# A change to a kernel

A Trainium2 kernel in Tile for eight cores. Each change is traced through the code before it is run; then its result is given, and at the end why.

## The inputs

From the reference program:

~~~python
D_MODEL = 1024
BATCH = 1
SEQ = 256
DEPTH = 2
N_A_LAYERS = DEPTH // 2
N_B_LAYERS = DEPTH - N_A_LAYERS
HG_HEADS = 8
HG_DK = D_MODEL // HG_HEADS
HG_DV = D_MODEL // HG_HEADS
HG_KEY = HG_HEADS * HG_DK
HG_VAL = HG_HEADS * HG_DV
HG_CHUNK = 64
ATT_HEADS = 8
ATT_HD = D_MODEL // ATT_HEADS
ATT_SCALE = ATT_HD ** -0.5
MOBA_BLOCK = 256
MOBA_TOPK = 3
Q_CHUNK = 16
NUM_BUCKETS = 32
MAX_DISTANCE = 1024
N_GROUPS = 4
EXPERTS_PER_GROUP = 8
N_EXPERTS = N_GROUPS * EXPERTS_PER_GROUP
EXPERT_TOPK = 2
EXPERT_FF = D_MODEL // 2
ROW_BLOCK = 128
EPS = 1e-6
kernel_name = 'hgrn2_moba_yoco_hmoe'
_drawn_inputs = setup_float32
def setup_float32(seed: int = 0) -> dict:
    key = jax.random.key(0)
    ks = jax.random.split(key, 24)
    def nrm(k, shape, scale):
        return jax.random.normal(k, shape, jnp.float32) * scale
    res = (2.0 * DEPTH) ** -0.5
    return {
        'x': nrm(ks[0], (BATCH, SEQ, D_MODEL), 1.0),
        'mix_norm': 1.0 + nrm(ks[1], (DEPTH, D_MODEL), 0.05),
        'ffn_norm': 1.0 + nrm(ks[2], (DEPTH, D_MODEL), 0.05),
        'hg_w_in': nrm(ks[3], (N_A_LAYERS, D_MODEL, 2 * HG_KEY + 2 * HG_VAL), D_MODEL ** -0.5),
        'hg_lb': nrm(ks[4], (N_A_LAYERS + 1, HG_KEY), 0.5),
        'hg_o_norm': 1.0 + nrm(ks[5], (N_A_LAYERS, HG_DV), 0.05),
        'hg_w_out': nrm(ks[6], (N_A_LAYERS, HG_VAL, D_MODEL), HG_VAL ** -0.5 * res),
        'kv_norm': 1.0 + nrm(ks[7], (D_MODEL,), 0.05),
        'w_kv': nrm(ks[8], (D_MODEL, 2 * ATT_HEADS * ATT_HD), D_MODEL ** -0.5),
        'k_norm': 1.0 + nrm(ks[9], (ATT_HD,), 0.05),
        'att_w_q': nrm(ks[10], (N_B_LAYERS, D_MODEL, ATT_HEADS * ATT_HD), D_MODEL ** -0.5),
        'q_norm': 1.0 + nrm(ks[11], (N_B_LAYERS, ATT_HD), 0.05),
        'att_w_o': nrm(ks[12], (N_B_LAYERS, ATT_HEADS * ATT_HD, D_MODEL), (ATT_HEADS * ATT_HD) ** -0.5 * res),
        'rel_bias': nrm(ks[13], (NUM_BUCKETS, ATT_HEADS), 0.5),
        'moe_w_group': nrm(ks[14], (DEPTH, D_MODEL, N_GROUPS), D_MODEL ** -0.5),
        'moe_b_group': nrm(ks[15], (DEPTH, N_GROUPS), 0.01),
        'moe_w_expert': nrm(ks[16], (DEPTH, D_MODEL, N_EXPERTS), D_MODEL ** -0.5),
        'moe_b_expert': nrm(ks[17], (DEPTH, N_EXPERTS), 0.01),
        'moe_w_in': nrm(ks[18], (DEPTH, N_EXPERTS, D_MODEL, 2 * EXPERT_FF), D_MODEL ** -0.5),
        'moe_w_out': nrm(ks[19], (DEPTH, N_EXPERTS, EXPERT_FF, D_MODEL), EXPERT_FF ** -0.5 * res),
    }
def setup_float32(seed=0):
    import zlib
    import numpy as np
    out = dict(_drawn_inputs(seed))
    spreads = {}
    factors = {'kv_norm': 4.582,
     'k_norm': 8.0,
     'q_norm': 5.829,
     'moe_b_group': 6.703,
     'moe_b_expert': 5.332}
    for name, (base, spread) in spreads.items():
        noise = np.random.default_rng([zlib.crc32(name.encode()), seed]).standard_normal(out[name].shape)
        drawn = base * np.exp(spread * noise) if base else spread * noise
        out[name] = __import__('jax').numpy.asarray(drawn.astype(out[name].dtype))
    for name, factor in factors.items():
        out[name] = (out[name] * factor).astype(out[name].dtype)
    return out
def setup_inputs():
    return {k: jnp.asarray(v).astype(jnp.bfloat16) for k, v in setup_float32(0).items()}
~~~

## The kernel

This version passes the check below. Parts that the changes do not touch are left out, as marked.

~~~python
import numpy as np
import ml_dtypes
import concourse.bass as bass
from concourse import mybir
BF = mybir.dt.bfloat16
F32 = mybir.dt.float32
FR = mybir.dt.float32r
F16 = mybir.dt.float16
ALL = ("core_a", "core_b", "hbm")
RG = [list(range(8))]
AF = mybir.ActivationFunctionType
ALU = mybir.AluOpType
AX = mybir.AxisListType
EPS = 1e-6
FMIN = 0.004
NS = 48
BSTART = [0, 1, 2, 3, 4, 5, 6, 7, 8, 9, 10, 11, 12, 13, 14, 15, 16, 21, 27, 35, 46, 59, 77, 99, 128, 166, 216]
def input_shard_spec():
    return {
        "hg_lb": (None, ALL),
        "hg_w_out": (None, ALL, None),
        "att_w_q": (None, None, ALL),
        "att_w_o": (None, ALL, None),
        "rel_bias": (None, ALL),
        "moe_w_in": (None, ALL, None, None),
        "moe_w_out": (None, ALL, None, None),
    }
def _consts():
    p = np.arange(128)
    parts = {}
# ... lines 31 to 42 left out
    return np.concatenate(list(parts.values()), 1).astype(ml_dtypes.bfloat16), pos
def _bias_onehot():
    o = np.zeros((33, 384), np.float32)
    for i in range(384):
        d = 255 - i
        if d < 0:
            o[32, i] = -1e30
        else:
            b = max(k for k in range(27) if BSTART[k] <= d)
            o[b, i] = 1.0
    return o.astype(ml_dtypes.bfloat16)
def kernel(tc, ins, outs):
    nc = tc.nc
    V, S, G, T, SP = nc.vector, nc.scalar, nc.gpsimd, nc.tensor, nc.sync
# ... lines 57 to 61 left out
    with ExitStack() as es:
        cp = es.enter_context(tc.sbuf_pool(name="cp", bufs=1))
        wp = es.enter_context(tc.sbuf_pool(name="wp", bufs=1))
        sb = es.enter_context(tc.sbuf_pool(name="sb", bufs=1))
        dr = es.enter_context(tc.tile_pool(name="dr", bufs=1, space=bass.MemoryType.DRAM))
# ... lines 67 to 69 left out
        def psf(name):
            return pp.tile([128, 512], F32, name=name, tag="ps")
        def psb(name):
            return pp.tile([128, 1024], BF, name=name, tag="ps")
        def act6():
            i = mybir.InstLoadActFuncSet(name=nc.get_next_instruction_name(), act_func_set_id=6, engine=mybir.EngineType.Activation)
            return S.add_instruction(i)
        def order(x, y):
            tc.add_manual_dep(x.ins, y.ins.name, mybir.DependencyInfo(mybir.DependencyClass.NoSync, mybir.DependencyReason.SCHED_ONLY), reason="order")
        def after(x, y):
            tc.add_manual_dep(x.ins, y.ins.name, mybir.DependencyInfo(mybir.DependencyClass.Sync, mybir.DependencyReason.DATA), reason="order")
        ncst = cnp.shape[1]
        cst = cp.tile([128, ncst], BF, name="cst")
        xa = [sb.tile([128, 1024], BF, name=f"xa{a}", tag=f"p{a}") for a in range(2)]
        xsrc = ins["x"][0].rearrange("(a p) d -> p a d", a=2)
        nvm = sb.tile([8, 128], BF, name="nvm")
        SP.dma_start(out=xa[0][:], in_=xsrc[:, 0])
        S.dma_start(out=xa[1][:], in_=xsrc[:, 1])
        S.dma_start(out=cst[:, 0:128], in_=cdram[:, 0:128])
        S.dma_start(out=nvm[:], in_=ins["mix_norm"][0].rearrange("(j p) -> j p", p=128))
        pid = nc.sync.partition_id()
        vpid = nc.vector.partition_id()
        ld6 = act6()
        nva = sb.tile([3, 128], BF, name="nva", tag="sq")
        G.dma_start(out=nva[0:2], in_=ins["hg_lb"][:, :])
        G.dma_start(out=nva[2:3], in_=ins["hg_o_norm"][:, :])
        nv = sb.tile([34, 128], BF, name="nv")
        G.dma_start(out=nv[8:24], in_=ins["ffn_norm"].rearrange("l (j p) -> (l j) p", p=128))
        G.dma_start(out=nv[0:8], in_=ins["mix_norm"][1].rearrange("(j p) -> j p", p=128))
        G.dma_start(out=nv[24:32], in_=ins["kv_norm"].rearrange("(j p) -> j p", p=128))
        G.dma_start(out=nv[32:33], in_=ins["q_norm"][:, :])
        G.dma_start(out=nv[33:34], in_=ins["k_norm"].rearrange("(l c) -> l c", l=1))
        win = sb.tile([128, 8, 4, 128], BF, name="win", tag="win")
        wsrc = ins["hg_w_in"][0].rearrange("(j p) (s c) -> p j s c", j=8, s=4)
        for s_ in (1, 3, 0, 2):
            SP.dma_start(out=win[:, :, s_], in_=wsrc[:, :, s_, bass.ds(pid * 128, 128)])
        wsrcb = cp.tile([128, 512], BF, name="wsrcb")
        V.memset(wsrcb[:], 1.0)
        wps = pw.tile([128, 512], F32, name="wps")
        def warm(n, inst, dst=None):
            for k in range(n):
                m = T.matmul((dst or wps)[:], wsrcb[:, 0:128], wsrcb[:], start=True, stop=True)
                if k == 0 and inst is not None:
                    after(m, inst)
        warm(11, None)
        mset = {}
        for name, val in (("o1024", 1.0 / 1024), ("o128", 1.0 / 128), ("ones", 1.0)):
            mset[name] = cp.tile([128, 128], BF, name=name)
            V.memset(mset[name][:], val)
        def C(name, n=None):
            if name in mset:
                return mset[name][:, 0:n or 128]
            o, w = cpos[name]
            return cst[:, o:o + (n or w)]
        wi, wo = {}, {}
        NSLOT = 15
        WINDOW = 4
        flight = []
        def stream(dst, src, gate=None):
            d = SP.dma_start(out=dst, in_=src)
            if len(flight) >= WINDOW + 2:
                after(d, flight[-WINDOW])
            if flight:
                order(d, flight[-1])
            if gate is not None:
                after(d, gate)
            flight.append(d)
        def wchunk(i, name):
            return wp.tile([128, 4, 1024], BF, name=name, tag=f"w{i % NSLOT}")
        def expert_pieces(l):
            for e in range(4):
                i = (l * 4 + e) * 3
                src = ins["moe_w_in"][l, e].rearrange("(j p) f -> p j f", j=8)
                wi[l, e] = []
                for c in range(2):
                    t = wchunk(i + c, f"wi{l}{e}{c}")
                    wi[l, e].append(t)
                    for h in range(4):
                        yield t[:, h], src[:, 4 * c + h]
                t = wchunk(i + 2, f"wo{l}{e}")
                wo[l, e] = t
                src = ins["moe_w_out"][l, e].rearrange("(f p) d -> p f d", p=128)
                for h in range(4):
                    yield t[:, h], src[:, h]
        pieces = [expert_pieces(0), expert_pieces(1)]
        def pump(l, n, gate=None):
            for _ in range(n):
                p = next(pieces[l], None)
                if p is not None:
                    stream(*p, gate=gate)
                    gate = None
        whob = sb.tile([128, 1024], BF, name="whob", tag="b4a")
        stream(whob[:], ins["hg_w_out"][0])
        stream(cst[:, 128:], cdram[:, 128:])
        wao = cp.tile([128, 1024], BF, name="wao")
        with nc.allow_non_contiguous_dma(reason="small vectors"):
            xo = sb.tile([32, 1024], BF, name="xo", tag="hrow")
            for a in range(2):
                stream(xo[a * 16:(a + 1) * 16], ins["x"][0, bass.ds(pid * 16 + a * 128, 16), :])
        pump(0, 48)
        nmp = psb("nmp")
        T.transpose(nmp[:, 0:8], nvm[:], C("ident", 8)[0:8])
        nmT = cp.tile([128, 8], F32, name="nmT")
        V.tensor_copy(nmT[:], nmp[:, 0:8])
        onesf = cp.tile([128, 1], F32, name="onesf")
        V.memset(onesf[:], 1.0)
        idf = cp.tile([128, 128], F32, name="idf")
        G.tensor_copy(idf[:], C("ident"))
        epst = cp.tile([128, 1], F32, name="epst")
        V.memset(epst[:], EPS)
        def rsqrt(dst, src, tmp, scale=1.0):
            S.activation(tmp, src, AF.Ln, bias=epst[0:tmp.shape[0]], scale=scale)
            S.activation(dst, tmp, AF.Exp, scale=-0.5)
        ss = sb.tile([128, 2], F32, name="ss")
        junk = sb.tile([128, 1024], BF, name="junk", tag="f0")
        hT0 = sb.tile([128, 8, 256], F16, name="hT0", tag="b4c")
        idh = cp.tile([128, 128], F16, name="idh")
        G.tensor_copy(idh[:], C("ident"))
        rs0 = sb.tile([128, 2], F32, name="rs0")
        xn = sb.tile([128, 2, 1024], F16, name="xn", tag="b4b")
        rr = sb.tile([128, 2], F32, name="rr")
        for a in range(2):
            S.activation(junk[:], xa[a][:], AF.Square, accum_out=ss[:, a:a + 1])
            rsqrt(rr[:, a:a + 1], ss[:, a:a + 1], rs0[:, a:a + 1], 1.0 / 1024)
            V.tensor_scalar(xn[:, a], xa[a][:], rr[:, a:a + 1], None, ALU.mult)
            for h in range(2):
                pt = pp.tile([128, 512], F16, name=f"xt{a}{h}", tag="ps")
                ptv = pt[:].rearrange("p (j t) -> p j t", j=4)
                js = slice(4 * h, 4 * h + 4)
                for j in range(4):
                    lastT = T.transpose(ptv[:, j], xn[:, a, (4 * h + j) * 128:(4 * h + j + 1) * 128], idh[:])
                if h == 0:
                    V.tensor_tensor(hT0[:, js, a * 128:(a + 1) * 128], ptv, nmT[:, js].unsqueeze(2).to_broadcast([128, 4, 128]), ALU.mult)
                else:
                    for j in range(4):
                        S.activation(hT0[:, 4 + j, a * 128:(a + 1) * 128], ptv[:, j], AF.Copy, scale=nmT[:, 4 + j:5 + j])
        lvp = psb("lvp")
        lastT = T.transpose(lvp[:, 0:3], nva[:], C("ident", 3)[0:3])
        lvT = cp.tile([128, 3], F32, name="lvT")
        V.tensor_copy(lvT[:], lvp[:, 0:3])
        warm(4, lastT)
        fp = psf("fp")
        fg = psf("fg")
# ... lines 213 to 216 left out
        for a in range(2):
            for j in range(8):
                lqv = T.matmul(qv[:, 256 + a * 128:384 + a * 128], hT0[:, j, a * 128:(a + 1) * 128], win[:, j, 2], start=j == 0, stop=j == 7)
        nvp = psb("nvp")
        nvx = T.transpose(nvp[:, 0:34], nv[:], C("ident", 34)[0:34])
        after(nvx, lqv)
        nvT = cp.tile([128, 34], F32, name="nvT")
        V.tensor_copy(nvT[:], nvp[:, 0:34])
        ffn = [nvT[:, 8 + 8 * l:16 + 8 * l] for l in range(2)]
        mxn, kvn = nvT[:, 0:8], nvT[:, 24:32]
        with nc.allow_non_contiguous_dma(reason="small vectors"):
            wrb, rb = [], []
            def router_loads(l):
                t = cp.tile([128, 8, 36], BF, name=f"wrb{l}")
                G.dma_start(out=t[:, :, 0:4], in_=ins["moe_w_group"][l].rearrange("(j p) e -> p j e", j=8))
                G.dma_start(out=t[:, :, 4:36], in_=ins["moe_w_expert"][l].rearrange("(j p) e -> p j e", j=8))
                wrb.append(t)
                t = cp.tile([32, 36], BF, name=f"rb{l}")
                G.dma_start(out=t[:, 0:4], in_=ins["moe_b_group"][l:l + 1].to_broadcast([32, 4]))
                G.dma_start(out=t[:, 4:36], in_=ins["moe_b_expert"][l:l + 1].to_broadcast([32, 32]))
                rb.append(t)
            router_loads(0)
        lbd = cp.tile([128, 4], F32, name="lbd")
        V.tensor_tensor(lbd[:, 0:1], lvT[:, 1:2], lvT[:, 0:1], ALU.subtract)
        S.activation(lbd[:, 1:2], lbd[:, 0:1], AF.Exp)
        lbr = cp.tile([128, 4], F32, name="lbr")
# ... lines 243 to 247 left out
        kD = sb.tile([128, 16, 256], FR, name="kD", tag="win")
        G.memset(kD[:, 0:4, 64:128].bitcast(F32), 0.0)
        G.memset(kD[:, 8:12, 192:256].bitcast(F32), 0.0)
        ef = sb.tile([128, 2, 256], F32, name="ef", tag="e2k")
        u = sb.tile([128, 2, 256], F32, name="u", tag="f1")
        lf = sb.tile([128, 256], F32, name="lf", tag="t1a")
        kk = sb.tile([128, 256], F32, name="kk", tag="t1b")
# ... lines 255 to 261 left out
        bb = sb.tile([128, 16, 16], F32, name="bb")
        V.tensor_tensor_scan(bb[:].rearrange("p i r -> p (i r)"), onesf[:].to_broadcast([128, 256]), lf[:], 0.0, ALU.mult, ALU.add)
        bl = sb.tile([128, 16, 16], F32, name="bl", tag="t1a")
        V.tensor_tensor(bl[:], bb[:], bb[:, :, 7:8].to_broadcast([128, 16, 16]), ALU.subtract)
        dd = sb.tile([128, 16, 16], F32, name="dd", tag="dd")
        V.tensor_tensor(dd[:], bb[:, :, 7:8].to_broadcast([128, 16, 16]), bb[:, :, 7].unsqueeze(1).to_broadcast([128, 16, 16]), ALU.subtract)
        V.tensor_scalar(dd[:], dd[:], 0.0, None, ALU.min)
        eqk = sb.tile([128, 2, 256], F32, name="eqk", tag="f0")
        D = sb.tile([128, 16, 16], F32, name="D", tag="D")
# ... lines 271 to 277 left out
        qs = sb.tile([128, 256], FR, name="qs", tag="qs")
        vv = sb.tile([128, 256], FR, name="vv", tag="vv")
# ... lines 280 to 284 left out
        for g, eng in ((0, V), (2, G), (1, V), (3, V)):
# ... lines 286 to 291 left out
            if g == 2:
                kdg = kdv
            if g == 1:
                qsi = V.scalar_tensor_tensor(qs[:], qv[:, 0:256], float(128.0 ** -0.5), eqk[:, 1], ALU.mult, ALU.mult)
                order(qsi, kdv)
            if g == 3:
                order(kdv, qsi)
        gon = sb.tile([128, 256], F32, name="gon", tag="gon")
        gi = V.scalar_tensor_tensor(gon[:], fg[:, 256:512], lvT[:, 2:3], u[:, 1], ALU.mult, ALU.mult)
        order(gi, kdv)
        who = sb.tile([128, 1024], FR, name="who", tag="b4b")
        wi_ = G.tensor_copy(who[:], whob[:])
        order(wi_, kdg)
        sc_ = G.tensor_scalar(nvT[:, 32:33], nvT[:, 32:33], float(128.0 ** -0.5), None, ALU.mult)
        order(sc_, kdg)
        with nc.allow_non_contiguous_dma(reason="small vectors"):
            relb = cp.tile([33, 1], BF, name="relb")
            m_ = G.memset(relb[:], 1.0)
            d_ = G.dma_start(out=relb[0:32], in_=ins["rel_bias"][:, :])
            order(m_, kdg)
            boh = cp.tile([33, 384], BF, name="boh")
            order(d_, kdg)
            d_ = G.dma_start(out=boh[:], in_=ohdram[:, :])
            order(d_, kdg)
            router_loads(1)
        wr = []
        for l in range(2):
            t = cp.tile([128, 8, 36], F32, name=f"wr{l}")
            w_ = G.tensor_tensor(t[:], wrb[l][:], ffn[l].unsqueeze(2).to_broadcast([128, 8, 36]), ALU.mult)
            order(w_, kdg)
            wr.append(t)
        sc = psf("sc")
        for I in range(16):
# ... lines 325 to 327 left out
        xres = cp.tile([128, 8, 32], F32, name="xres0", tag="xr0")
        pt = psb("xot")
        ptv = pt[:, 0:256].rearrange("p (j t) -> p j t", j=8)
        for j in range(8):
            T.transpose(ptv[:, j], xo[:, j * 128:(j + 1) * 128], C("ident", 32)[0:32])
        V.tensor_copy(xres[:], ptv)
        sT = sb.tile([128, 384], FR, name="sT")
        V.tensor_tensor(sT[:, 0:256], sc[:, 0:256], C("cmask"), ALU.mult)
        V.tensor_tensor(sT[:, 256:384], sc[:, 256:384], C("cmask", 128), ALU.mult)
        oT = psf("oT")
        T.matmul(oT[:, 0:256], vv[:, 0:128], sT[:, 0:256], start=True, stop=False)
        T.matmul(oT[:, 128:256], vv[:, 128:256], sT[:, 256:384], start=False, stop=True)
        osq = sb.tile([128, 256], BF, name="osq", tag="sq")
        S.activation(osq[:], oT[:, 0:256], AF.Square)
# ... lines 342 to 344 left out
        orr = sb.tile([128, 2], F32, name="orr")
        rsqrt(orr[:], om[:, 0:2], rs0[:])
        og = sb.tile([128, 256], FR, name="og", tag="og")
        V.tensor_tensor(og[:], oT[:, 0:256], gon[:], ALU.mult)
        def part_tiles(tag):
            return [sb.tile([128, 2, 512], F16, name=f"p{tag}{h}", tag=f"p{h}") for h in range(2)]
        def project_out(ogT, w, scl, tag):
            part = part_tiles(tag)
            for h in range(2):
                for a in range(2):
                    ps = psf(f"po{a}{h}")
                    lt = T.matmul(ps[:], ogT[:, a * 128:(a + 1) * 128], w[:, h * 512:(h + 1) * 512], start=True, stop=True)
                    if a == 0:
                        S.activation(part[h][:, a], ps[:], AF.Copy, scale=scl[:, a:a + 1])
                    else:
                        pv_ = V.tensor_scalar(part[h][:, a], ps[:], scl[:, a:a + 1], None, ALU.mult)
            if tag == "a":
                pump(1, 9, pv_)
            warm(10, lt)
            return part, lt
        def a2a_rows(part, tag):
            rcv = [sb.tile([128, 2, 512], F16, name=f"rcv{tag}{h}", tag=f"r{h}") for h in range(2)]
            with tc.collective(replica_groups=RG, shared_outs=[r[:] for r in rcv], sems=2, stream="s") as cc:
                incs = [cc.remote_dma_broadcast_einops(rcv[h][:], part[h][:], remote_sem=cc.sems[h], rearrange="R (S q) a c -> S (R q) a c") for h in range(2)]
                for h in range(2):
                    cc.wait_inc(cc.sems[h], incs[h], acquire=[rcv[h][:]])
            return rcv
        def a2a_sum(part, xold, tag):
            rcv = a2a_rows(part, tag)
            ps = psf(f"as{tag}")
            psv = ps[:, 0:256].rearrange("p (j t) -> p j t", j=8)
            xnew = cp.tile([128, 8, 32], F32, name=f"xres{tag}", tag="xr" + ("0" if tag[0] == "m" else "1"))
            for j in range(8):
                for a in range(2):
                    T.matmul(psv[:, j, a * 16:(a + 1) * 16], rcv[j // 4][:, a, (j % 4) * 128:(j % 4 + 1) * 128], C("sel", 16), start=True, stop=True)
            V.tensor_tensor(xnew[:], xold[:], psv, ALU.add)
            return xnew
        def rstd_T(x, tag):
            sq = sb.tile([128, 256], BF, name=f"sq{tag}", tag="sq")
            S.activation(sq[:], x[:].rearrange("p j t -> p (j t)"), AF.Square)
            ps = psf(f"ms{tag}")
            for j in range(8):
                lt = T.matmul(ps[:, 0:32], C("o1024"), sq[:, j * 32:(j + 1) * 32], start=j == 0, stop=j == 7)
            if tag == "a":
                warm(14, lt)
            r = sb.tile([128, 32], F32, name=f"rs{tag}", tag="rst")
            rsqrt(r[:], ps[:, 0:32], r[:])
            return r[:].unsqueeze(1).to_broadcast([128, 8, 32])
        fps = [pf.tile([128, 512], F32, name="fps"), wps]
        Sm = cp.tile([128, 8, 64], BF, name="Sm")
        Sw = cp.tile([128, 8, 64], BF, name="Sw")
# ... lines 396 to 398 left out
        for e in range(4):
            ac4.append(cp.tile([128, 4, NS], BF, name=f"ac{e}"))
        yT = []
        for pr in range(2):
            yT.append(cp.tile([128, 8, 128], BF, name=f"yT{pr}"))
            order(G.memset(yT[pr][:], 0.0), kdg)
        def moe(l, x, xrp=None):
            r = rstd_T(x, f"m{l}")
            xnf = sb.tile([128, 8, 32], F32, name=f"xnf{l}", tag="xnf")
# ... lines 408 to 411 left out
            hT = sb.tile([128, 8, 32], BF, name=f"hT{l}", tag="hTb")
            V.tensor_tensor(hT[:], xnf[:], ffn[l].unsqueeze(2).to_broadcast([128, 8, 32]), ALU.mult)
            pts = [psb(f"ht{l}{h}") for h in range(2)]
            for j in range(8):
                lt = T.transpose(pts[j // 4][0:32, j * 128:(j + 1) * 128], hT[:, j], C("ident"))
            if l == 1:
                G.tensor_copy(xrp[:, :, :, 0:16], x[:].rearrange("p j (a q) -> p j a q", a=2))
                for h in range(2):
                    for a in range(2):
                        g = 32 * a
                        for j in range(4):
                            m = T.matmul(fps[h][g:g + 32, j * 128:(j + 1) * 128], xrp[:, 4 * h + j, a], idf[:], start=j == 0, stop=False)
                            after(m, lt)
                lt = m
            warm(20 - 11 * l, lt, psf("wps1") if l else None)
            hrow = sb.tile([32, 1056], BF, name=f"hrow{l}", tag="hrow")
            lgs = sb.tile([32, 36], F32, name=f"lgs{l}", tag="lgs")
            V.tensor_tensor(lgs[:], lg[0:32, 0:36], rb[l][:], ALU.add)
            gs = sb.tile([32, 8], F32, name=f"gs{l}", tag="gs")
            V.tensor_reduce(gs[:, 0:1], lgs[:, 0:4], axis=AX.X, op=ALU.max, negate=True)
            geq = sb.tile([32, 4], F32, name=f"geq{l}", tag="geq")
            V.tensor_scalar(geq[:], lgs[:, 0:4], gs[:, 0:1], 1e30, ALU.add, ALU.mult)
            eg = sb.tile([32, 4], F32, name=f"eg{l}", tag="eg")
            S.activation(eg[:], lgs[:, 0:4], AF.Exp, bias=gs[:, 0:1], accum_out=gs[:, 1:2])
            em = sb.tile([32, 4, 8], F32, name=f"em{l}", tag="em")
            V.tensor_tensor(em[:], lgs[:, 4:36].rearrange("t (g e) -> t g e", g=4), geq[:].unsqueeze(2).to_broadcast([32, 4, 8]), ALU.add)
            emf = em[:].rearrange("t g e -> t (g e)")
            m8 = sb.tile([32, 8], F32, name=f"m8{l}", tag="m8")
            V.max(m8[:], emf)
            g2 = V.tensor_scalar(gs[:, 2:3], m8[:, 0:1], -1.0, None, ALU.mult)
            ee = sb.tile([32, 32], F32, name=f"ee{l}", tag="ee")
# ... lines 443 to 448 left out
            sel = sb.tile([32, 32], F32, name=f"sel{l}", tag="selw")
# ... lines 450 to 456 left out
            hall = sb.tile([128, 2, 1056], BF, name=f"hall{l}", tag="b4a")
# ... lines 458 to 462 left out
            M = sb.tile([128, 8], BF, name=f"M{l}", tag="M")
            V.tensor_scalar(M[:].rearrange("p (a e) -> p a e", a=2), w4d, 0.0, None, ALU.is_gt)
            posm = sb.tile([128, 8], F32, name=f"posm{l}", tag="posm")
            V.tensor_scalar(posm[:], M[:], -1000.0, 1000.0, ALU.mult, ALU.add)
            W4 = sb.tile([128, 2, 4], F32, name=f"W4{l}", tag="W4")
# ... lines 468 to 472 left out
            posb = sb.tile([128, 8], BF, name=f"posb{l}", tag="posb")
# ... lines 474 to 476 left out
            xe = sb.tile([128, 8, 4 * NS], BF, name=f"xe{l}", tag="b4b")
            for jj in range(4):
# ... lines 479 to 486 left out
                if jj % 2 == 0:
                    S.copy(dst, src)
                else:
                    V.tensor_copy(dst, src)
            ptw = psb(f"swt{l}")
            for a in range(2):
                for pr in range(2):
                    T.transpose(ptw[:, pr * 256 + a * 128:pr * 256 + (a + 1) * 128],
                                Sw[:, a * 4 + pr * 2:a * 4 + pr * 2 + 2].rearrange("p e s -> p (e s)"), C("ident"))
            SwT = sb.tile([128, 2, 256], BF, name=f"SwT{l}", tag="SwT")
            S.copy(SwT[:].rearrange("p a b -> p (a b)"), ptw[:, 0:512])
            ys = sb.tile([128, 2, 1024], BF, name=f"ys{l}", tag="b4c")
            acts = []
            def second(e):
                pr, k = e // 2, e % 2
                py = psf(f"y{l}{e}")
                pyv = py[:].rearrange("p (j s) -> p j s", j=8)
                for j in range(8):
                    for fb in range(4):
                        T.matmul(pyv[:, j, 0:NS], wo[l, e][:, fb, j * 128:(j + 1) * 128], acts[e][:, fb, 0:NS], start=fb == 0, stop=fb == 3)
                S.copy(yT[pr][:, :, k * 64:k * 64 + NS], pyv[:, :, 0:NS])
                if e == 1:
                    pts = [psb(f"yt{l}{pr}{h}") for h in range(2)]
                    for j in range(8):
                        T.transpose(pts[j // 4][:, j * 128:(j + 1) * 128], yT[pr][:, j], C("ident"))
                        if j == 3:
                            V.tensor_copy(ys[:, pr, 0:512], pts[0][:, 0:512])
                    S.copy(ys[:, pr, 512:1024], pts[1][:, 512:1024])
            for e in range(4):
                hu = psf(f"hu{l}{e}")
                for fb, j in ([(fb, j) for j in range(8) for fb in range(8)] if e % 3 == 0 else [(fb, j) for fb in range(8) for j in range(8)]):
                        T.matmul(hu[:, fb * NS:(fb + 1) * NS], wi[l, e][j // 4][:, j % 4, fb * 128:(fb + 1) * 128],
                                 xe[:, j, e * NS:(e + 1) * NS], start=j == 0 and (e % 3 > 0 or fb == 0), stop=j == 7 and (e % 3 > 0 or fb == 7))
                th = sb.tile([128, 4 * NS], F32, name=f"th{l}{e}", tag=("t1a", "t1b")[e % 2])
# ... lines 521 to 527 left out
            cb = {}
            def first(h):
                for a in range(2):
                    cb[h, a] = psf(f"cb{l}{a}{h}")
                    m = T.matmul(cb[h, a][:], SwT[:, 0, a * 128:(a + 1) * 128], ys[:, 0, h * 512:(h + 1) * 512], start=True, stop=False)
                return m
            pz = [psf(f"y{l}3{h}") for h in range(2)]
            steps = [(fb, h) for fb in range(4) for h in range(2)]
            for fb, h in steps:
                for j in range(4):
                    T.matmul(pz[h][:, j * 64:j * 64 + NS], wo[l, 3][:, fb, (4 * h + j) * 128:(4 * h + j + 1) * 128], acts[3][:, fb, 0:NS],
                             start=fb == 0 and j == 0, stop=fb == 3 and j == 3)
            f0 = first(0)
            S.copy(yT[1][:, 0:4, 64:64 + NS], pz[0][:, 0:256].rearrange("p (j s) -> p j s", j=4)[:, :, 0:NS])
            V.tensor_copy(yT[1][:, 4:8, 64:64 + NS], pz[1][:, 0:256].rearrange("p (j s) -> p j s", j=4)[:, :, 0:NS])
            pts = [psb(f"yt{l}1{h}") for h in range(2)]
            for j in range(8):
                lt = T.transpose(pts[j // 4][:, j * 128:(j + 1) * 128], yT[1][:, j], C("ident"))
                if j == 0:
                    order(lt, f0)
                if j == 3:
                    V.tensor_copy(ys[:, 1, 0:512], pts[0][:, 0:512])
# ... lines 550 to 552 left out
            for h in range(2):
                for a in range(2):
                    ps = cb[h, a]
                    lt = T.matmul(ps[:], SwT[:, 1, a * 128:(a + 1) * 128], ys[:, 1, h * 512:(h + 1) * 512], start=False, stop=True)
                    if a == 0:
                        pe_ = S.copy(part[h][:, a], ps[:])
                    else:
                        pv_ = V.tensor_copy(part[h][:, a], ps[:])
            if l == 0:
                stream(wao[:], ins["att_w_o"][0], gate=pv_)
                pump(1, 4)
                held.append(pv_)
                ld = act6()
                after(ld, pe_)
                warm(14, lt)
            return part
        part, poh = project_out(og, who, orr, "h")
        vr = psf("vr")
        after(T.matmul(vr[0:1, 0:384], relb[:], boh[:], start=True, stop=True), poh)
        vrow = sb.tile([1, 384], BF, name="vrow")
        V.tensor_copy(vrow[:], vr[0:1, 0:384])
        vd = dr.tile([1, 384], BF, name="vd")
        G.dma_start(out=vd[:], in_=vrow[:])
        H = cp.tile([128, 2, 256], BF, name="H")
        for a in range(2):
            vap = vd[0:1, 0:256]
            G.dma_start(out=H[:, a, 0:128 * (a + 1)], in_=bass.AP(vap.tensor, vap.offset + 128 - 128 * a, [[1, 128], [1, 128 * (a + 1)]]))
        xres = a2a_sum(part, xres, "h")
        wkv = cp.tile([128, 8, 2, 128], F16, name="wkvh")
        wq = cp.tile([128, 8, 128], F16, name="wqh")
        wraw = sb.tile([128, 8, 3, 128], BF, name="wraw", tag="win")
        ksrc = ins["w_kv"].rearrange("(j p) (s c) -> p j s c", j=8, s=2)
        for s_ in range(2):
            stream(wraw[:, :, 1 + s_], ksrc[:, :, s_, bass.ds(pid * 128, 128)])
        stream(wraw[:, :, 0], ins["att_w_q"][0].rearrange("(j p) c -> p j c", j=8))
        xres = a2a_sum(moe(0, xres), xres, "m0")
        fk = G.tensor_tensor(wkv[:].rearrange("p j s c -> p j (s c)"), wraw[:, :, 1:3].rearrange("p j s c -> p j (s c)"), kvn.unsqueeze(2).to_broadcast([128, 8, 256]), ALU.mult)
        after(fk, held[0])
        fq = G.tensor_tensor(wq[:], wraw[:, :, 0], mxn.unsqueeze(2).to_broadcast([128, 8, 128]), ALU.mult)
        order(fq, fk)
        r = rstd_T(xres, "a")
        xnT = sb.tile([128, 8, 32], F16, name="xnT")
        xg = V.tensor_tensor(xnT[:], xres[:], r, ALU.mult)
        pump(1, 14, xg)
        xall = sb.tile([128, 8, 256], F16, name="xall", tag="b4a")
        with tc.collective(replica_groups=RG, shared_outs=[xall[:]], sems=1, stream="x") as cc:
            (recv,) = cc.sems
            inc = cc.remote_dma_broadcast_einops(xall[:], xnT[:].rearrange("p j t -> p (j t)"), remote_sem=recv, repeat="R p f -> S p R f")
            cc.wait_inc(recv, inc, acquire=[xall[:]])
        xv = xall[:].rearrange("p r (j a q) -> p j a r q", j=8, a=2)
        qk = {}
        va = psf("va")
        qn = sb.tile([128, 2, 256], F16, name="qn", tag="D")
        qsq = sb.tile([128, 512], BF, name="qsq", tag="t1a")
        qr = sb.tile([128, 512], F32, name="qr", tag="e2k")
        vb = sb.tile([128, 256], BF, name="vb", tag="sq")
        vT = sb.tile([128, 256], BF, name="vT", tag="vv")
        for i, w in ((1, wkv[:, :, 0]), (0, wq[:])):
            sl = slice(i * 256, (i + 1) * 256)
            qk[i] = psf(f"qk{i}")
            for j in range(8):
                T.matmul(qk[i][:, 0:256], w[:, j], xv[:, j], start=j == 0, stop=j == 7)
            S.activation(qsq[:, sl], qk[i][:, 0:256], AF.Square)
            if i == 1:
                for j in range(8):
                    T.matmul(va[:, 0:256], wkv[:, j, 1], xv[:, j], start=j == 0, stop=j == 7)
                V.tensor_copy(vT[:], va[:, 0:256])
            lt = T.matmul(qk[i][:, 256:512], C("o128"), qsq[:, sl], start=True, stop=True)
            rsqrt(qr[:, sl], qk[i][:, 256:512], qr[:, sl])
            if i == 0:
                warm(5, lt)
            V.scalar_tensor_tensor(qn[:, i], qk[i][:, 0:256], nvT[:, 32 + i:33 + i], qr[:, sl], ALU.mult, ALU.mult)
        vtp = psb("vtp")
        for a in range(2):
            T.transpose(vtp[:, a * 128:(a + 1) * 128], vT[:, a * 128:(a + 1) * 128], C("ident"))
        V.tensor_copy(vb[:], vtp[:, 0:256])
        nmx = sb.tile([128, 2], F32, name="nmx")
        den = sb.tile([128, 2], F32, name="den")
        rden = sb.tile([128, 2], F32, name="rden")
        P = sb.tile([128, 2, 256], BF, name="P", tag="dd")
        ppt = psb("ppt")
        sts = []
        for a in range(2):
# ... lines 636 to 643 left out
        for a in (1, 0):
# ... lines 645 to 648 left out
            for k in range(a + 1):
                lt = T.transpose(ppt[:, (a + k) * 128:(a + k + 1) * 128], P[:, a, k * 128:(k + 1) * 128], C("ident"))
        warm(2, lt)
        PT = sb.tile([128, 384], BF, name="PT", tag="gon")
        V.tensor_copy(PT[:], ppt[:, 0:384])
        oa = psf("oa")
        T.matmul(oa[:, 0:256], vb[:, 0:128], PT[:, 0:256], start=True, stop=False)
        T.matmul(oa[:, 128:256], vb[:, 128:256], PT[:, 256:384], start=False, stop=True)
        oab = sb.tile([128, 256], BF, name="oab", tag="og")
        V.tensor_copy(oab[:], oa[:, 0:256])
        part, _ = project_out(oab, wao, rden, "a")
        xres = a2a_sum(part, xres, "a")
        xrp = sb.tile([128, 8, 2, 32], F32, name="xrp", tag="e2k")
        G.memset(xrp[:], 0.0)
        part = moe(1, xres, xrp)
        rcv = a2a_rows(part, "m1")
        fall = [sb.tile([128, 2, 512], BF, name=f"fall{h}", tag=f"f{h}") for h in range(2)]
        fin = [sb.tile([64, 512], BF, name=f"fin{h}", tag=("hrow", "D")[h]) for h in range(2)]
# ... lines 667 to 684 left out
~~~

## The check

Each version is built for the chip and then run in the instruction-level simulator with its race detector on. The run must end, and the outputs must be finite and agree with the reference within bounds. A version can fail by a data race, a semaphore race, a deadlock, NaN or inf, wrong values, a read of memory that it has not written, or a refusal by the build. The simulator fills memory that was never written with NaN and refuses most reads of bytes that still belong to an earlier tile. Tile gives a tile its slot at its first write; tiles of one tag take their slots in the order in which the code first writes them, while other ready work may be reordered; a deadlock over slots is found when the kernel is built.

## Change 1, to the kernel above

~~~diff
--- before.py
+++ after.py
@@ -82,25 +82,25 @@
         cst = cp.tile([128, ncst], BF, name="cst")
         xa = [sb.tile([128, 1024], BF, name=f"xa{a}", tag=f"p{a}") for a in range(2)]
         xsrc = ins["x"][0].rearrange("(a p) d -> p a d", a=2)
-        nvm = sb.tile([8, 128], BF, name="nvm")
+        nvm = sb.tile([128, 8], BF, name="nvm")
         SP.dma_start(out=xa[0][:], in_=xsrc[:, 0])
         S.dma_start(out=xa[1][:], in_=xsrc[:, 1])
         S.dma_start(out=cst[:, 0:128], in_=cdram[:, 0:128])
-        S.dma_start(out=nvm[:], in_=ins["mix_norm"][0].rearrange("(j p) -> j p", p=128))
+        S.dma_start(out=nvm[:], in_=ins["mix_norm"][0].rearrange("(p j) -> p j", p=128))
         pid = nc.sync.partition_id()
         vpid = nc.vector.partition_id()
         ld6 = act6()
-        nva = sb.tile([3, 128], BF, name="nva", tag="sq")
+        nva = sb.tile([5, 128], BF, name="nva", tag="sq")
         G.dma_start(out=nva[0:2], in_=ins["hg_lb"][:, :])
         G.dma_start(out=nva[2:3], in_=ins["hg_o_norm"][:, :])
-        nv = sb.tile([34, 128], BF, name="nv")
-        G.dma_start(out=nv[8:24], in_=ins["ffn_norm"].rearrange("l (j p) -> (l j) p", p=128))
-        G.dma_start(out=nv[0:8], in_=ins["mix_norm"][1].rearrange("(j p) -> j p", p=128))
-        G.dma_start(out=nv[24:32], in_=ins["kv_norm"].rearrange("(j p) -> j p", p=128))
-        G.dma_start(out=nv[32:33], in_=ins["q_norm"][:, :])
-        G.dma_start(out=nv[33:34], in_=ins["k_norm"].rearrange("(l c) -> l c", l=1))
+        G.dma_start(out=nva[3:4], in_=ins["q_norm"][:, :])
+        G.dma_start(out=nva[4:5], in_=ins["k_norm"].rearrange("(l c) -> l c", l=1))
+        nv = cp.tile([128, 4, 8], BF, name="nv")
+        G.dma_start(out=nv[:, 0:2], in_=ins["ffn_norm"].rearrange("l (p j) -> p l j", p=128))
+        G.dma_start(out=nv[:, 2], in_=ins["mix_norm"][1].rearrange("(p j) -> p j", p=128))
+        G.dma_start(out=nv[:, 3], in_=ins["kv_norm"].rearrange("(p j) -> p j", p=128))
         win = sb.tile([128, 8, 4, 128], BF, name="win", tag="win")
-        wsrc = ins["hg_w_in"][0].rearrange("(j p) (s c) -> p j s c", j=8, s=4)
+        wsrc = ins["hg_w_in"][0].rearrange("(p j) (s c) -> p j s c", j=8, s=4)
         for s_ in (1, 3, 0, 2):
             SP.dma_start(out=win[:, :, s_], in_=wsrc[:, :, s_, bass.ds(pid * 128, 128)])
         wsrcb = cp.tile([128, 512], BF, name="wsrcb")
@@ -139,7 +139,7 @@
         def expert_pieces(l):
             for e in range(4):
                 i = (l * 4 + e) * 3
-                src = ins["moe_w_in"][l, e].rearrange("(j p) f -> p j f", j=8)
+                src = ins["moe_w_in"][l, e].rearrange("(p j) f -> p j f", j=8)
                 wi[l, e] = []
                 for c in range(2):
                     t = wchunk(i + c, f"wi{l}{e}{c}")
@@ -167,10 +167,8 @@
             for a in range(2):
                 stream(xo[a * 16:(a + 1) * 16], ins["x"][0, bass.ds(pid * 16 + a * 128, 16), :])
         pump(0, 48)
-        nmp = psb("nmp")
-        T.transpose(nmp[:, 0:8], nvm[:], C("ident", 8)[0:8])
         nmT = cp.tile([128, 8], F32, name="nmT")
-        V.tensor_copy(nmT[:], nmp[:, 0:8])
+        V.tensor_copy(nmT[:], nvm[:])
         onesf = cp.tile([128, 1], F32, name="onesf")
         V.memset(onesf[:], 1.0)
         idf = cp.tile([128, 128], F32, name="idf")
@@ -197,16 +195,16 @@
                 ptv = pt[:].rearrange("p (j t) -> p j t", j=4)
                 js = slice(4 * h, 4 * h + 4)
                 for j in range(4):
-                    lastT = T.transpose(ptv[:, j], xn[:, a, (4 * h + j) * 128:(4 * h + j + 1) * 128], idh[:])
+                    lastT = T.transpose(ptv[:, j], xn[:, a].rearrange("t (p j) -> t j p", j=8)[:, 4 * h + j], idh[:])
                 if h == 0:
                     V.tensor_tensor(hT0[:, js, a * 128:(a + 1) * 128], ptv, nmT[:, js].unsqueeze(2).to_broadcast([128, 4, 128]), ALU.mult)
                 else:
                     for j in range(4):
                         S.activation(hT0[:, 4 + j, a * 128:(a + 1) * 128], ptv[:, j], AF.Copy, scale=nmT[:, 4 + j:5 + j])
         lvp = psb("lvp")
-        lastT = T.transpose(lvp[:, 0:3], nva[:], C("ident", 3)[0:3])
-        lvT = cp.tile([128, 3], F32, name="lvT")
-        V.tensor_copy(lvT[:], lvp[:, 0:3])
+        lastT = T.transpose(lvp[:, 0:5], nva[:], C("ident", 5)[0:5])
+        lvT = cp.tile([128, 5], F32, name="lvT")
+        V.tensor_copy(lvT[:], lvp[:, 0:5])
         warm(4, lastT)
         fp = psf("fp")
         fg = psf("fg")
@@ -217,19 +215,14 @@
         for a in range(2):
             for j in range(8):
                 lqv = T.matmul(qv[:, 256 + a * 128:384 + a * 128], hT0[:, j, a * 128:(a + 1) * 128], win[:, j, 2], start=j == 0, stop=j == 7)
-        nvp = psb("nvp")
-        nvx = T.transpose(nvp[:, 0:34], nv[:], C("ident", 34)[0:34])
-        after(nvx, lqv)
-        nvT = cp.tile([128, 34], F32, name="nvT")
-        V.tensor_copy(nvT[:], nvp[:, 0:34])
-        ffn = [nvT[:, 8 + 8 * l:16 + 8 * l] for l in range(2)]
-        mxn, kvn = nvT[:, 0:8], nvT[:, 24:32]
+        ffn = [nv[:, l] for l in range(2)]
+        mxn, kvn = nv[:, 2], nv[:, 3]
         with nc.allow_non_contiguous_dma(reason="small vectors"):
             wrb, rb = [], []
             def router_loads(l):
-                t = cp.tile([128, 8, 36], BF, name=f"wrb{l}")
-                G.dma_start(out=t[:, :, 0:4], in_=ins["moe_w_group"][l].rearrange("(j p) e -> p j e", j=8))
-                G.dma_start(out=t[:, :, 4:36], in_=ins["moe_w_expert"][l].rearrange("(j p) e -> p j e", j=8))
+                t = (cp.tile([128, 8, 4], BF, name=f"wg{l}"), cp.tile([128, 8, 32], BF, name=f"we{l}"))
+                G.dma_start(out=t[0][:], in_=ins["moe_w_group"][l].rearrange("(p j) e -> p j e", j=8))
+                G.dma_start(out=t[1][:], in_=ins["moe_w_expert"][l].rearrange("(p j) e -> p j e", j=8))
                 wrb.append(t)
                 t = cp.tile([32, 36], BF, name=f"rb{l}")
                 G.dma_start(out=t[:, 0:4], in_=ins["moe_b_group"][l:l + 1].to_broadcast([32, 4]))
@@ -300,9 +293,9 @@
         gi = V.scalar_tensor_tensor(gon[:], fg[:, 256:512], lvT[:, 2:3], u[:, 1], ALU.mult, ALU.mult)
         order(gi, kdv)
         who = sb.tile([128, 1024], FR, name="who", tag="b4b")
-        wi_ = G.tensor_copy(who[:], whob[:])
+        wi_ = G.tensor_copy(who[:].rearrange("c (j p) -> c j p", j=8), whob[:].rearrange("c (p j) -> c j p", j=8))
         order(wi_, kdg)
-        sc_ = G.tensor_scalar(nvT[:, 32:33], nvT[:, 32:33], float(128.0 ** -0.5), None, ALU.mult)
+        sc_ = G.tensor_scalar(lvT[:, 3:4], lvT[:, 3:4], float(128.0 ** -0.5), None, ALU.mult)
         order(sc_, kdg)
         with nc.allow_non_contiguous_dma(reason="small vectors"):
             relb = cp.tile([33, 1], BF, name="relb")
@@ -317,8 +310,9 @@
         wr = []
         for l in range(2):
             t = cp.tile([128, 8, 36], F32, name=f"wr{l}")
-            w_ = G.tensor_tensor(t[:], wrb[l][:], ffn[l].unsqueeze(2).to_broadcast([128, 8, 36]), ALU.mult)
-            order(w_, kdg)
+            for k, (lo, hi) in enumerate(((0, 4), (4, 36))):
+                w_ = G.tensor_tensor(t[:, :, lo:hi], wrb[l][k][:], ffn[l].unsqueeze(2).to_broadcast([128, 8, hi - lo]), ALU.mult)
+                order(w_, kdg)
             wr.append(t)
         sc = psf("sc")
         for I in range(16):
@@ -329,7 +323,7 @@
         pt = psb("xot")
         ptv = pt[:, 0:256].rearrange("p (j t) -> p j t", j=8)
         for j in range(8):
-            T.transpose(ptv[:, j], xo[:, j * 128:(j + 1) * 128], C("ident", 32)[0:32])
+            T.transpose(ptv[:, j], xo[:].rearrange("t (p j) -> t j p", j=8)[:, j], C("ident", 32)[0:32])
         V.tensor_copy(xres[:], ptv)
         sT = sb.tile([128, 384], FR, name="sT")
         V.tensor_tensor(sT[:, 0:256], sc[:, 0:256], C("cmask"), ALU.mult)
@@ -359,7 +353,7 @@
                     else:
                         pv_ = V.tensor_scalar(part[h][:, a], ps[:], scl[:, a:a + 1], None, ALU.mult)
             if tag == "a":
-                pump(1, 9, pv_)
+                pump(1, 10, pv_)
             warm(10, lt)
             return part, lt
         def a2a_rows(part, tag):
@@ -419,8 +413,8 @@
                 for h in range(2):
                     for a in range(2):
                         g = 32 * a
-                        for j in range(4):
-                            m = T.matmul(fps[h][g:g + 32, j * 128:(j + 1) * 128], xrp[:, 4 * h + j, a], idf[:], start=j == 0, stop=False)
+                        for j in range(8):
+                            m = T.matmul(fps[h][g:g + 32, :].rearrange("t (p j) -> t j p", j=8)[:, j], xrp[:, j, a], idf[:, 64 * h:64 * h + 64], start=j == 0, stop=False)
                             after(m, lt)
                 lt = m
             warm(20 - 11 * l, lt, psf("wps1") if l else None)
@@ -497,13 +491,16 @@
             S.copy(SwT[:].rearrange("p a b -> p (a b)"), ptw[:, 0:512])
             ys = sb.tile([128, 2, 1024], BF, name=f"ys{l}", tag="b4c")
             acts = []
+            def wo2(e, fb, j):
+                w = wo[l, e][:, fb]
+                return w.rearrange("f (p j) -> f j p", j=8)[:, j] if l == 0 else w[:, j * 128:(j + 1) * 128]
             def second(e):
                 pr, k = e // 2, e % 2
                 py = psf(f"y{l}{e}")
                 pyv = py[:].rearrange("p (j s) -> p j s", j=8)
                 for j in range(8):
                     for fb in range(4):
-                        T.matmul(pyv[:, j, 0:NS], wo[l, e][:, fb, j * 128:(j + 1) * 128], acts[e][:, fb, 0:NS], start=fb == 0, stop=fb == 3)
+                        T.matmul(pyv[:, j, 0:NS], wo2(e, fb, j), acts[e][:, fb, 0:NS], start=fb == 0, stop=fb == 3)
                 S.copy(yT[pr][:, :, k * 64:k * 64 + NS], pyv[:, :, 0:NS])
                 if e == 1:
                     pts = [psb(f"yt{l}{pr}{h}") for h in range(2)]
@@ -535,7 +532,7 @@
             steps = [(fb, h) for fb in range(4) for h in range(2)]
             for fb, h in steps:
                 for j in range(4):
-                    T.matmul(pz[h][:, j * 64:j * 64 + NS], wo[l, 3][:, fb, (4 * h + j) * 128:(4 * h + j + 1) * 128], acts[3][:, fb, 0:NS],
+                    T.matmul(pz[h][:, j * 64:j * 64 + NS], wo2(3, fb, 4 * h + j), acts[3][:, fb, 0:NS],
                              start=fb == 0 and j == 0, stop=fb == 3 and j == 3)
             f0 = first(0)
             S.copy(yT[1][:, 0:4, 64:64 + NS], pz[0][:, 0:256].rearrange("p (j s) -> p j s", j=4)[:, :, 0:NS])
@@ -560,7 +557,7 @@
                         pv_ = V.tensor_copy(part[h][:, a], ps[:])
             if l == 0:
                 stream(wao[:], ins["att_w_o"][0], gate=pv_)
-                pump(1, 4)
+                pump(1, 6)
                 held.append(pv_)
                 ld = act6()
                 after(ld, pe_)
@@ -581,19 +578,21 @@
         wkv = cp.tile([128, 8, 2, 128], F16, name="wkvh")
         wq = cp.tile([128, 8, 128], F16, name="wqh")
         wraw = sb.tile([128, 8, 3, 128], BF, name="wraw", tag="win")
-        ksrc = ins["w_kv"].rearrange("(j p) (s c) -> p j s c", j=8, s=2)
+        ksrc = ins["w_kv"].rearrange("(p j) (s c) -> p j s c", j=8, s=2)
         for s_ in range(2):
             stream(wraw[:, :, 1 + s_], ksrc[:, :, s_, bass.ds(pid * 128, 128)])
-        stream(wraw[:, :, 0], ins["att_w_q"][0].rearrange("(j p) c -> p j c", j=8))
+        stream(wraw[:, :, 0], ins["att_w_q"][0].rearrange("(p j) c -> p j c", j=8))
         xres = a2a_sum(moe(0, xres), xres, "m0")
         fk = G.tensor_tensor(wkv[:].rearrange("p j s c -> p j (s c)"), wraw[:, :, 1:3].rearrange("p j s c -> p j (s c)"), kvn.unsqueeze(2).to_broadcast([128, 8, 256]), ALU.mult)
         after(fk, held[0])
         fq = G.tensor_tensor(wq[:], wraw[:, :, 0], mxn.unsqueeze(2).to_broadcast([128, 8, 128]), ALU.mult)
         order(fq, fk)
+        wap = cp.tile([128, 1024], BF, name="wap")
+        order(G.tensor_copy(wap[:].rearrange("c (j p) -> c j p", j=8), wao[:].rearrange("c (p j) -> c j p", j=8)), fq)
         r = rstd_T(xres, "a")
         xnT = sb.tile([128, 8, 32], F16, name="xnT")
         xg = V.tensor_tensor(xnT[:], xres[:], r, ALU.mult)
-        pump(1, 14, xg)
+        pump(1, 15, xg)
         xall = sb.tile([128, 8, 256], F16, name="xall", tag="b4a")
         with tc.collective(replica_groups=RG, shared_outs=[xall[:]], sems=1, stream="x") as cc:
             (recv,) = cc.sems
@@ -621,7 +620,7 @@
             rsqrt(qr[:, sl], qk[i][:, 256:512], qr[:, sl])
             if i == 0:
                 warm(5, lt)
-            V.scalar_tensor_tensor(qn[:, i], qk[i][:, 0:256], nvT[:, 32 + i:33 + i], qr[:, sl], ALU.mult, ALU.mult)
+            V.scalar_tensor_tensor(qn[:, i], qk[i][:, 0:256], lvT[:, 3 + i:4 + i], qr[:, sl], ALU.mult, ALU.mult)
         vtp = psb("vtp")
         for a in range(2):
             T.transpose(vtp[:, a * 128:(a + 1) * 128], vT[:, a * 128:(a + 1) * 128], C("ident"))
@@ -656,7 +655,7 @@
         T.matmul(oa[:, 128:256], vb[:, 128:256], PT[:, 256:384], start=False, stop=True)
         oab = sb.tile([128, 256], BF, name="oab", tag="og")
         V.tensor_copy(oab[:], oa[:, 0:256])
-        part, _ = project_out(oab, wao, rden, "a")
+        part, _ = project_out(oab, wap, rden, "a")
         xres = a2a_sum(part, xres, "a")
         xrp = sb.tile([128, 8, 2, 32], F32, name="xrp", tag="e2k")
         G.memset(xrp[:], 0.0)
~~~

### Trace

1. The hunks, in order.
 - Loads: `nvm` becomes [128,8]. `nva` grows to 5 rows (tag `sq`) and takes q_norm and k_norm. `nv` moves to `cp` as [128,4,8]. `win` rows go from `(j p)` to `(p j)`.
 - `expert_pieces`: `moe_w_in` rows become `(p j)`.
 - The `nmp` transpose is removed.
 - `xn` transposes read with stride 8; `lvp`/`lvT` get 5 columns.
 - The `nvp`/`nvT` block is removed; `ffn`, `mxn`, `kvn` are views of `nv`; router weights split into `wg`, `we`.
 - `who` is permuted on copy; `sc_` scales `lvT[:, 3:4]`; `wr` is built in two parts; `xo` transposes are strided.
 - Pumps go 9→10, 4→6, 14→15.
 - `fps` seeding uses strided outputs and 8 values of `j`.
 - `wo2` strides the stationary operand for l=0.
 - `ksrc` and `att_w_q` rows become `(p j)`; new `wap` (`cp`, [128,1024] BF); `qn` reads `lvT[:, 3 + i]`; `project_out` takes `wap`.

2. Does every feature index agree? The new rule is feature = 8p+j at partition p, block j. `xn[:, a].rearrange("t (p j) -> t j p", j=8)[:, 4 * h + j]` gives block 0: 0, 8, ..., 1016; block 7: 7, 15, ..., 1023. `nvm`, `win`, `xo` and both router tables use 8p+j. `who[c, j*128+p]` holds `whob[c, 8p+j]`, so block j read in `a2a_sum` is again 8p+j. `hT` and `hrow` keep column j*128+p, and `wi` row (p, j) is 8p+j. The gather to `xe` is partly left out and unchanged.

3. The outputs of the experts. With l=0, `wo2` selects columns 8p+j, so `xres` from "m0" stays in the new order. With l=1, `wo2` takes `w[:, j * 128:(j + 1) * 128]`, so `part` is in natural order, which the final sum needs. The seed must then be natural too: for h=1, j=3, p'=5 the column is 5*8+3=43, natural feature 512+43=555, and `idf[:, 64:128]` selects partition 69, 69*8+3=555. First (h=0, j=0, p'=0) gives 0, last (h=1, j=7, p'=63) gives 1023. They agree.

4. Do the eight strided writes into one bank keep their sums? j=0 has start=True and clears the bits of the 2 KiB bank over the written quadrant, as the Trainium skill's PSUM page states. Blocks 1 to 7 touch disjoint columns with clear bits, so they overwrite and set. a=0 and a=1 are quadrants 0 and 1. The later `warm` for l=1 uses `psf("wps1")`, not `fps[1]`. Closed.

5. Scalars. `nva[3:4]` is q_norm, `nva[4:5]` k_norm; `lvT[:, 3 + i]` is q for i=0, k for i=1, and `sc_` scales column 3 only, after the `lvT` copy. The five-column BF transpose writes words of two slots; the odd fifth zeroes column 5, which nobody reads. The GpSimd multiplies take SBUF operands only. Removed `after(nvx, lqv)` ordered only the removed transpose; `nv` readers now depend on its three DMAs.

6. Does `wap` deadlock? GpSimd runs `fk`, `fq`, then the copy, which waits for `stream(wao[:], ..., gate=pv_)`. `pv_` is the last vector copy of `moe(0)`, earlier in the data flow, and needs nothing from `wap`. `project_out` for "a" comes after. No cycle.

7. Do the pumps fail? The `next(pieces[l], None)` guard makes surplus calls empty. The printed layer-1 pumps total 31 rather than 27; the rest are left out. The six pieces after `moe(0)` go to the tags `w12` and `w13`, which no layer-0 tile uses, so they wait for no slot release. Closed.

8. Space: `wap` is 2048 bytes in a pool of single buffers. Sum of the new printed tiles, bytes per partition, 32-byte padded.
 - `wp`: 15 slots × 8192 = 122880.
 - `cp` without `cst`: `wsrcb` 1024, three constants 768, `wao` 2048, `idf` 512, `idh` 256, `nmT`+`onesf`+`epst`+`lvT` 128, `nv` 64, router loads 1152, `rb` 192, `lbd`+`lbr`+`relb` 96, `boh` 768, `wr` 2304, `xr0`+`xr1` 2048, `Sm`+`Sw` 2048, `ac` 1536, `yT` 4096, `H` 1024, `wkvh` 4096, `wqh` 2048, `wap` 2048. Total 28256.
 - `sb`, large tags: `p0/p1` 4096, `r0/r1` 4096, `win` 16384 (`kD`), `f0/f1` 4096, `b4a` 4224, `b4b` 4096, `b4c` 4096, `hrow` 2112, `e2k` 2048, `t1a/t1b` 2048, `dd`+`D`+`qs`+`vv` 4096, `bb` 1024, `gon` 1024, `sT` 1536, `og` 1024, `sq` 512. Total 56512.
 - `sb`, rest: `nvm` 32, `ss`+`rs0`+`rr`+`orr` 128, `rst` 128, `xnf` 1024, `hTb` 512, `SwT` 1024, `vrow` 768, `xnT` 512, `nmx`+`den`+`rden` 96, the small router tiles (`lgs` 160, `em`, `ee`, `selw` 128 each, eight of 32) 800. Total 5024.
 - Sum: 122880+28256+56512+5024 = 212672.

9. What does `cst` add? `_consts` is left out, but printed uses need `ident` 128, `cmask` 256 and `sel` 16 columns: at least 400 columns, 800 bytes. That makes at least 213472. The Trainium skill's SBUF page gives 224 KiB active less 16 KiB of DMA scratch, 208 KiB = 212992. The sum is over by at least 480 bytes.

10. Does the same count let the earlier version in? Subtract `wap` 2048 and `nv` 64, add back old `nv` 256, the `nvm` difference 224 and `nvT` 160: a net 1472 less. That gives 213472−1472 = 212000, which leaves 992 for the rest of `cst` and unseen tiles. So the passing version fits this limit, and 1472 more does not. The page's figure is marked approximate, and tiles in left-out lines could only add.

11. Weighing. The permutation, the seed of `fps`, the scalars and the ordering all close. The one open place is the new persistent tile `wap`: the removals return far less than it takes, and the printed tiles alone exceed the usable partition. Such a fault would be met at the build, before any value is computed. The forecast is a refusal for lack of space, held back only by the approximate limit.

Verdict before the run: the build refuses it (chance of passing: 42 in 100).

### Result

The version was refused by the build.

~~~text
ValueError: Not enough space for pool "sb" with 60.09375 kb per partition, max_allocated=0 in MemoryType.SB. There was 58.8125 kb per partition left
Pool allocated at kernel.py:74
~~~

## Trying a fix

Steps 8 to 11 found this fault. Pool `sb` wants 60.09375 KiB, exactly the 61536 bytes of step 8's `sb` lines, against 58.8125 KiB left, so 1312 bytes are missing. `wap` takes 2048 bytes of `cp`; housing it in a used slot covers that.

~~~diff
--- before.py
+++ after.py
@@ -588,5 +588,5 @@
         fq = G.tensor_tensor(wq[:], wraw[:, :, 0], mxn.unsqueeze(2).to_broadcast([128, 8, 128]), ALU.mult)
         order(fq, fk)
-        wap = cp.tile([128, 1024], BF, name="wap")
+        wap = sb.tile([128, 1024], BF, name="wap", tag="win")
         order(G.tensor_copy(wap[:].rearrange("c (j p) -> c j p", j=8), wao[:].rearrange("c (p j) -> c j p", j=8)), fq)
         r = rstd_T(xres, "a")
~~~

The `win` slot already holds 16384 bytes for `kD`, so `sb` does not grow, and 62272 bytes remain for its 61536. `wap` waits for `wraw`, last read by `fk` and `fq`, which precede the copy on GpSimd. No later printed tile has this tag. The risk is a left-out tile using `win` before `project_out` for "a", or a value fault that the refusal hid; both seem small. Chance of passing: 86 in 100.

The patched version passed the check.

The run confirms that the build finds room once `wap` shares the `win` slot, and that the left-out lines bring no slot deadlock; the patched version was not run on a chip. The patch cures the fault and gives up no part of the change, nor any printed overlap, since `order(..., fq)` already put the copy behind the last readers of `wraw`. The printed `b4b` slot, 4096 bytes, also looks large enough; no run tested it.

## Why change 1 failed

A tile with a tag of its own, or with a name of its own and no tag, in a pool with `bufs=1` is charged for as long as its pool is open, here the whole kernel, however short its use, while tiles of one tag share a slot of the largest one's size. That is how Tile allots pool slots. Before the change `project_out` read `wao` itself, so no second copy existed, and 160 bytes per partition were spare.

On a chip. The build refuses this version, so no program exists and nothing reaches a chip.

The trace in hindsight. The forecast was right. Steps 8 to 10 decided it. Step 8's two `sb` sums recount to the pool size that the build printed. Step 9 gave "at least 480 bytes" over; the difference of 832 from the true shortfall lies in the left-out part of `_consts` or other unprinted tiles, assuming the 208 KiB limit. Step 10's net of 1472 recounts correctly; its 992 less 832 leaves the earlier kernel 160 bytes. Step 9 used the left-out `_consts` only as a lower bound, and steps 2 and 7 rested on partly unprinted lines. The pass of the patched version settles, for the simulator, the doubts on permutation, `fps` seeding, pumps and ordering.

To carry over. When a change adds a tile with its own slot to a single-buffer pool, add up the padded bytes of every pool against the space left, and subtract only what the removed tiles really return. A 2048-byte tile that shares a tag whose slot is already at least 2048 bytes adds nothing, provided that the uses of that slot do not have to overlap.
